# A change to a kernel

A Trainium2 kernel in raw Bass. Each change is traced through the code before it is run; then its result is given, and at the end why.

## The inputs

From the reference program:

~~~python
D_MODEL = 1024
BATCH = 1
SEQ = 256
DEPTH = 2
EPS = 1e-6
ROPE_THETA = 10000.0
NEG_INF = -1e30
D_FF = 2816
N_BRANCH = 3
MIX_WIDTH = 512
MLA_HEADS = 8
MLA_Q_RANK = 256
MLA_KV_RANK = 128
MLA_NOPE = 64
MLA_ROPE = 32
MLA_V = 64
MLA_QK = MLA_NOPE + MLA_ROPE
ATTN_BLOCK_Q = 128
GDN_HEADS = 4
GDN_DK = 128
GDN_DV = 128
GDN_CONV = 4
GDN_CHUNK = 64
MOBA_HEADS = 8
MOBA_DH = 64
MOBA_BLOCK = 256
MOBA_TOPK = 3
MOBA_QCHUNK = 64
IN_SPLITS = (
    MLA_Q_RANK,
    MLA_KV_RANK,
    MLA_ROPE,
    GDN_HEADS * GDN_DK,
    GDN_HEADS * GDN_DK,
    GDN_HEADS * GDN_DV,
    GDN_HEADS,
    GDN_HEADS,
    GDN_HEADS * GDN_DV,
    3 * MOBA_HEADS * MOBA_DH,
    N_BRANCH * D_MODEL,
)
D_IN = sum(IN_SPLITS)
SC_GROUPS = 8
SC_WIDTH = 512
SC_WIDTH_CONV = 3
CF_GROUPS = 8
CF_WIDTH = 512
CF_WIDTH_CONV = 31
EV_IN = 3 * SC_WIDTH + 2 * CF_WIDTH
EV_OUT_IN = SC_WIDTH + CF_WIDTH
LRU_HEADS = 8
LRU_WIDTH = 512
LRU_BLOCK = LRU_WIDTH // LRU_HEADS
LRU_CONV = 4
LRU_C = 8.0
def setup_inputs(seed=0):
    out = dict(first_inputs(seed))
    for name, value in second_inputs(seed + 1).items():
        if name != "x":
            out[name + "_2"] = value
    return out
def setup_inputs(seed=0):
    import zlib
    import numpy as np
    out = dict(_drawn_inputs(seed))
    spreads = {}
    factors = {'ffa_norm': 2.938,
     'mla_cq_norm': 8.0,
     'mla_ckv_norm': 8.0,
     'mla_q_norm': 8.0,
     'mla_k_norm': 8.0,
     'gdn_out_norm': 4.845,
     'moba_q_norm': 8.0,
     'moba_k_norm': 8.0,
     'ffb_norm': 3.761,
     'ev_cf_conv_b_2': 20.542,
     'ev_cf_ln_g_2': 21.388,
     'ev_cf_ln_b_2': 64.0,
     'od_lru_conv_b_2': 200.0,
     'od_lru_ba_2': 200.0,
     'od_lru_bx_2': 200.0,
     'od_q_norm_g_2': 143.672,
     'od_k_norm_g_2': 154.743,
     'ffn_conv_b_2': 64.0,
     'mix_norm_g_2': 2.86,
     'ffn_norm_g_2': 8.0,
     'od_lru_wa_2': 47.504,
     'od_lru_wx_2': 29.104,
     'od_lru_lam_2': 48.304,
     'od_lru_conv_w_2': 8.0}
    for name, (base, spread) in spreads.items():
        noise = np.random.default_rng([zlib.crc32(name.encode()), seed]).standard_normal(out[name].shape)
        drawn = base * np.exp(spread * noise) if base else spread * noise
        out[name] = jnp.asarray(drawn.astype(out[name].dtype))
    for name, factor in factors.items():
        out[name] = (out[name] * factor).astype(out[name].dtype)
    return out
~~~

## The kernel

This version passes the check below. Parts that the changes do not touch are left out, as marked.

~~~python
from contextlib import ExitStack
import numpy as np
import concourse.bass as bass
from concourse import mybir
F32 = mybir.dt.float32
F32R = mybir.dt.float32r
ACT = mybir.ActivationFunctionType
ALU = mybir.AluOpType
AX = mybir.AxisListType
PART = 128
TOK = 256
TT = TOK // PART
DM = 1024
KC = DM // PART
FF = 2816
FT = FF // PART
DEPTH = 2
EPS = 1e-6
NEG = -1e30
UC = 1024
RAW = 3
SLOTS = 6
AHEAD = SLOTS - 1
WARM = 16
MH, MD = 8, 64
LH, LN, LR, LV = 8, 64, 32, 64
LD = LN + LR
QR, KVR = 256, 128
GH, GD, GK = 4, 128, 4
CFK, SCK = 31, 3
TAP_STEP = 4
TAP_ROWS = PART // TAP_STEP
TAP_GROUPS = -(-CFK // TAP_STEP)
UPAD = TOK + TAP_STEP * TAP_GROUPS
USPAN = UPAD - TAP_STEP
DG, DH, DD = 3, 4, 64
DW = DG * DH * DD
# ... lines 38 to 43 stand in the diff
MIX_NORMS = (1, 4)
SUM_NORMS = tuple(sorted(FFN_NORMS + MIX_NORMS))
FFN_UNITS = (("ffa", 0), ("ffb", 0), ("ffa", 1), ("ffb", 1), ("ffn", 0), ("ffn", 1))
RAW_MIXES = (0, 1)
def plan():
    at, n = {}, 0
    def run(name, count):
        nonlocal n
        at[name] = n
        n += count
    for l in range(DEPTH):
        run(("ffa", l), 3 * FT)
        run(("small", l), 4)
        run(("gdn", l), 12)
        run(("z", l), 4)
        run(("moba", l), 12)
        run(("gates_a", l), 8)
        run(("gates_b", l), 8)
        run(("up", l), 3)
        run(("gates_c", l), 8)
        run(("branch", l), 12)
        run(("out", l), 8)
# ... lines 66 to 77 left out
def order():
    seq, pos = [], {}
    def take(name, units):
        pos[name] = len(seq)
        seq.extend(units)
# ... lines 83 to 130 left out
CONST, N_CONST = columns(
    [("ident", 128), ("tri", 128), ("id64", 64), ("m0", 64), ("m0t", 64), ("mt", (LEVELS - 2) * 64), ("causal", 128),
     ("cosm", TT * 32), ("sinm", TT * 32), ("cosl", TT * 16), ("sinl", TT * 16), ("rows", TAP_ROWS)])
LATE, N_LATE = columns([("dneg", 9 * 128), ("wa", 512), ("wx", 512)])
def constants():
    out, late = np.zeros((PART, N_CONST), np.float32), np.zeros((PART, N_LATE), np.float32)
# ... lines 137 to 142 left out
    put("rows", (i % TAP_ROWS == np.arange(TAP_ROWS)[None, :]).astype(np.float32))
# ... lines 144 to 172 left out
class Events:
    def __init__(self, sem, steps):
        self.sem, self.steps, self.done = sem, {s: n for n, s in enumerate(steps)}, 0
# ... lines 176 to 197 left out
def build(nc, stream, params, consts, late_in, x_in, out):
    with ExitStack() as ctx:
        def sb(name, shape, dt=F32):
            return ctx.enter_context(nc.sbuf_tensor(name, shape, dt))
        def sem(name):
            return ctx.enter_context(nc.semaphore(name))
        raw = sb("raw", [PART, RAW, UC])
        w_hi = sb("w_hi", [PART, SLOTS, UC], F32R)
        w_lo = sb("w_lo", [PART, SLOTS, UC], F32R)
        x = sb("x", [PART, KC, TOK])
        tmp = sb("tmp", [PART, KC, TOK])
        a_both = sb("a_both", [PART, 20, 2, TOK], F32R)
        a_hi, a_lo = a_both[:, :, 0, :], a_both[:, :, 1, :]
        par = sb("par", [PART, N_HALVED + N_WHOLE])
        con = sb("con", [PART, N_CONST])
        ones = sb("ones", [PART, PART])
        nhalf = sb("nhalf", [PART, 64])
        sc = sb("sc", [PART, 512])
        diag = sb("diag", [PART, TOK])
        gates = sb("gates", [PART, 24, TOK])
        arena = sb("arena", [PART, 13184])
        ps = ctx.enter_context(nc.psum_tensor("ps", [PART, 8, 512], F32))
# ... lines 220 to 225 left out
        consts_loaded = sem("consts_loaded")
        sq_sum, rrow_ready, gs_ready = sem("sq_sum"), sem("rrow_ready"), sem("gs_ready")
        lo_copied, gu_added = sem("lo_copied"), sem("gu_added")
        xg_hi, xg_ready = sem("xg_hi"), sem("xg_ready")
        x_ready, sq_ready, stat_ready, var_ready = sem("x_ready"), sem("sq_ready"), sem("stat_ready"), sem("var_ready")
        rs_ready, diag_ready, bc_ready = sem("rs_ready"), sem("diag_ready"), sem("bc_ready")
        hn_ready, h_hi_ready, h_ready = sem("hn_ready"), sem("h_hi_ready"), sem("h_ready")
        gate_act, gu_ready, gu_hi_ready, gu_split = sem("gate_act"), sem("gu_ready"), sem("gu_hi_ready"), sem("gu_split")
        conv_in, conv_used = sem("conv_in"), sem("conv_used")
        dve_chain, act_chain, pool_chain = sem("dve_chain"), sem("act_chain"), sem("pool_chain")
        loop_chain = sem("loop_chain")
        cb_ready, conv_ready, silu_th = sem("cb_ready"), sem("conv_ready"), sem("silu_th")
        z_th, zs_ready, m_ready, gate_evac = sem("z_th"), sem("zs_ready"), sem("m_ready"), sem("gate_evac")
        scores_ready, nmax_ready, exp_done, p_ready = sem("scores_ready"), sem("nmax_ready"), sem("exp_done"), sem("p_ready")
        pt_ps, pt_ready, o_ready, o_hi, o_split = sem("pt_ps"), sem("pt_ready"), sem("o_ready"), sem("o_hi"), sem("o_split")
        merge_read, mix_ready, mix_hi, mix_split = sem("merge_read"), sem("mix_ready"), sem("mix_hi"), sem("mix_split")
        pe_ev = [Events(sem("pe_step"), PE_STEPS)]
        dve_ev = [Events(sem("dve_step"), DVE_STEPS)]
        act_ev = [Events(sem("act_step"), ACT_STEPS)]
        pool_ev = [Events(sem("pool_step"), POOL_STEPS)]
        PE, DV, AC, PO = pe_ev[0], dve_ev[0], act_ev[0], pool_ev[0]
        PE2, DV2 = Events(sem("pe_step2"), PE2_STEPS), Events(sem("dve_step2"), DVE2_STEPS)
# ... lines 248 to 254 stand in the diff
        d_scores, d_nmax, d_exp, d_p = sem("d_scores"), sem("d_nmax"), sem("d_exp"), sem("d_p")
        d_ptps, d_pt, d_o, d_hi, d_lo = sem("d_ptps"), sem("d_pt"), sem("d_o"), sem("d_hi"), sem("d_lo")
        def before(t):
            return t - sum(n < t for n in FFN_NORMS)
        def wide_tiles(F):
            return (FT - 3) * (F // FT) + F % FT - 1
        def gate_at(l, i):
            return POS["gates", l] + i if i < EARLY_GATES else POS["late_gates", l] + i - EARLY_GATES
        def fill_at(l, fill):
            kind, i = fill
            return gate_at(l, i) if kind == "g" else POS["branch_gdn", l] + i
        def pair_stats(p):
            return [sc[:, 448 + 16 * p + 4 * i:452 + 16 * p + 4 * i] for i in range(4)]
        def half(name, i=0, n=1):
            lo, _ = HALVED[name]
            return par[:, lo + i:lo + i + n]
        def whole(name, i=0, n=1):
            lo, _ = WHOLE[name]
            return par[:, N_HALVED + lo + i:N_HALVED + lo + i + n]
        def const(name, i=0, n=None):
            lo, hi = CONST[name]
            return con[:, lo + i:(hi if n is None else lo + i + n)]
# ... lines 277 to 281 left out
        def over(ap, n):
            return ap.unsqueeze(2).broadcast_to([PART, ap.shape[1], n])
        def each(ap, n):
            return ap.unsqueeze(1).broadcast_to([PART, n, ap.shape[1]])
# ... lines 286 to 331 left out
        msum, mB = reg(4096, 4, 512), reg(0, 2, 512)
        gh2 = reg(1536, 2, TOK)
        gus = reg(2048, 2, 512)
        rrow = reg(3072, TOK)
        ssum = reg(3328, 2, TOK)
        glo = reg(3840, 2, TOK)
        F2 = 2 * DEPTH * FT
        gflat = gates[:, :, :].rearrange("p a b -> p (a b)")
        late = gflat[:, 0:N_LATE]
        dneg = late[:, 0:9 * 128].rearrange("p (a b) -> p a b", b=3 * 128)
        gr = lambda lo, *d: (gflat[:, lo:lo + int(np.prod(d))] if len(d) == 1 else
                             gflat[:, lo:lo + int(np.prod(d))].rearrange("p (a b) -> p a b", b=d[-1]))
        ub = reg(0, 4, UPAD)
        cf = reg(1152, 4, TOK)
        cx = reg(2176, 4, TOK + SCK - 1)
        csb = reg(3208, 4, TOK)
        ysc = reg(4232, 4, TOK)
        o2 = reg(5256, 8, TOK)
        lnth = reg(7304, 4, TOK)
        ur = reg(8328, 4 * TAP_STEP, USPAN)
        er, er2 = tmp[:, 4, :], tmp[:, 5, :]
        ev_pair = [reg(4232 + 512 * i, 512) for i in range(2)]
# ... lines 354 to 359 stand in the diff
        qkv = reg(3088, TT, 3 * DW)
        Pd = [reg(7696, 3, 384), reg(8848, 3, 384)]
        PTd = [reg(10000, 3, 384), reg(11152, 3, 384)]
        dsq = {"k": reg(10000, TT, DW), "q": reg(10000 + 2 * DW, TT, DW)}
        dil = {"k": qkv[:, :, DW:2 * DW], "q": qkv[:, :, 0:DW]}
        dss = {"k": sc[:, 352:376], "q": sc[:, 376:400]}
        drs = {"k": sc[:, 400:424], "q": sc[:, 424:448]}
        dgain = sc[:, 448:449]
        qTd, kTd = reg(0, 6, TOK), reg(1536, 6, TOK)
        orow = tmp[:, 0, :]
        thr, thi, aa = gr(2200, 4, TOK), gr(3224, 4, TOK), gr(4248, 4, TOK)
        tqb, gin = tmp[:, 0:4, :], tmp[:, 4:8, :]
        block = ctx.enter_context(nc.Block())
        @block.sync
        def _(sp):
            g0 = N_HALVED + WHOLE["ffa", 0][0]
            sp.dma_start(par[:, g0:g0 + KC], params[:, g0:g0 + KC]).then_inc(gain_loaded, 16)
            for i in range(2):
                sp.dma_start(x[:, 2 * i:2 * i + 2, :], x_in[:, 2 * i:2 * i + 2, :]).then_inc(x_loaded[i], 16)
            sp.dma_start(raw[:, 1, :], stream[1]).then_inc(raw_loaded[1], 16)
            sp.dma_start(raw[:, 2, :], stream[2]).then_inc(raw_loaded[2], 16)
            def load(u):
                sp.wait_ge(split_ready, u - RAW + 1)
                sp.dma_start(raw[:, u % RAW, :], stream[STREAM[u]]).then_inc(raw_loaded[u % RAW], 16)
            def load_ffn(n0):
                for u in range(max(n0, RAW), n0 + 4):
                    load(u)
                if n0 == 0:
                    sp.dma_start(con[:], consts).then_inc(consts_loaded, 16)
                with sp.Fori(0, FT - 2) as r:
                    for i, shift in enumerate((1, 1, -2)):
                        u = n0 + 4 + i
                        sp.wait_ge(split_ready, 3 * r + u - RAW + 1)
                        sp.dma_start(raw[:, u % RAW, :], stream[bass.ds(3 * r + u + shift, 1)].rearrange("o p n -> (o p) n")
                                     ).then_inc(raw_loaded[u % RAW], 16)
# ... lines 395 to 405 stand in the diff
                load_ffn(n0)
# ... lines 407 to 413 stand in the diff
                sp.dma_start(out[:, c, :], x[:, c, :]).then_inc(stored, 16)
            sp.wait_ge(stored, 16 * KC)
            sp.wait_ge(late_loaded, 16)
        @block.scalar
        def _(act):
            chain = [0]
            def link(ins):
                chain[0] += 1
                ins.then_inc(act_chain, 1)
                act.wait_ge(act_chain, chain[0])
            def split(u, j=0):
                if u >= UNITS:
                    return
                act.wait_ge(raw_loaded[u % RAW], 16 * (u // RAW + 1 + 2 * j))
                if u >= SLOTS:
                    act.wait_ge(unit_used, u - SLOTS + 1 + 6 * j)
                nc.scalar.activation(w_hi[:, u % SLOTS, :], raw[:, u % RAW, :], ACT.Copy).then_inc(hi_ready, 1)
            def norm(t):
                for c in range(KC):
                    act.wait_ge(x_ready, 8 * (t - 1) + c + 1)
                    nc.scalar.activation(tmp[:, c, :], x[:, c, :], ACT.Square).then_inc(sq_ready, 1)
                for c in range(KC):
# ... lines 436 to 544 left out
            def attention(l, kind, chunk, scale, rs=None):
                n0 = 8 * l + 4 * kind
                for j in range(4):
                    for f in FILLS[kind][j][0]:
# ... lines 549 to 554 left out
                    f, = FILLS[kind][j][1]
# ... lines 556 to 561 left out
                f = LAST_FILL[kind]
# ... lines 563 to 565 left out
            def mixer(l):
# ... lines 567 to 616 left out
                def moba_split(*units):
                    for i in units:
# ... lines 619 to 722 left out
                    v = ps[0:LD, b:b + 2, :].rearrange("p b (h t) -> p (b h) t", t=TOK)
                    if gain is None:
                        nc.scalar.activation(o, v, ACT.Copy).then_inc(*AC.sig(l, name))
                    else:
                        nc.scalar.activation(o, v, ACT.Copy, scale=gain).then_inc(*AC.sig(l, name))
                attention(l, 1, 8, None, sc[:, 192:208])
                for dp in range(4):
                    split(POS["branch_mla", l] + dp + AHEAD)
                    if dp:
                        mix_high(l, dp - 1)
                mix_high(l, 3)
                for k in range(KC):
                    split(POS["out", l] + k + AHEAD)
            def mix_high(l, dp):
                act.wait_ge(mix_ready, 4 * l + dp + 1)
                nc.scalar.activation(a_hi[:, 2 * dp:2 * dp + 2, :], msum[:, dp, :].rearrange("p (a b) -> p a b", b=TOK), ACT.Copy).then_inc(mix_hi, 1)
            def current_tap(F, p, j=0):
                lo = HALVED["fconv", (F - F2) // FT][0] + 4 * ((F - F2) % FT)
                w = par[:, lo + 2:lo + 3] if isinstance(j, int) else par[:, bass.ds(lo + 2 + 8 * j, 1)]
                b = par[:, lo + 3:lo + 4] if isinstance(j, int) else par[:, bass.ds(lo + 3 + 8 * j, 1)]
                act.wait_ge(gs_ready, F + 1 + 2 * j)
                nc.scalar.activation(gh2[:, p, :], gus[:, p, 0:TOK], ACT.Identity, scale=w, bias=b).then_inc(conv_in, 1)
# ... lines 745 to 754 stand in the diff
                        e = nc.scalar.activation(cf[:, i, :], bank(2 + p, (i % 2) * TOK, (i % 2 + 1) * TOK), ACT.Identity,
                                                 scale=0.5, bias=whole("cfbias", i))
                    e.then_inc(*AC2.sig(0, f"cf{p}"))
                for i in range(4):
                    u = n0 + 8 + 2 * i
                    if i < 3:
                        split(u + AHEAD)
                    if i in (1, 2):
                        conv_out(i - 1)
                    split(u + 1 + AHEAD)
                    if i == 2:
                        split(u + 2 + AHEAD)
                        for p in range(2):
                            act.wait_ge(*DV2.at(0, f"cen{p}"))
                            nc.scalar.activation(flat(tmp[:, 2 * p:2 * p + 2, :]), flat(cf[:, 2 * p:2 * p + 2, :]), ACT.Square
                                                 ).then_inc(*AC2.sig(0, f"lnsq{p}"))
                b0, e0 = n0 + 16, POS["ev_out"]
                split(b0 + AHEAD)
                split(b0 + 1 + AHEAD)
                def ysc_high(q):
                    act.wait_ge(b_read, q + 1)
                    nc.scalar.activation(a_hi[:, 8 + 2 * q:10 + 2 * q, :], o2[:, 2 * q:2 * q + 2, :], ACT.Copy).then_inc(*AC2.sig(0, f"ysc_hi{q}"))
# ... lines 777 to 791 left out
            def odd():
# ... lines 793 to 802 left out
                def dil_split(*units):
                    for i in units:
# ... lines 805 to 893 left out
            for l in range(DEPTH):
# ... lines 895 to 900 left out
                if l:
                    lo, hi = HALVED["cfconv"]
                    for j in range(TAP_STEP):
                        act.dma_start(wrep[TAP_ROWS * j:TAP_ROWS * (j + 1), :, :],
                                      params[:, lo:hi].rearrange("(q c) n -> c q n", c=TAP_ROWS)).then_inc(taps_loaded, 16)
                ffn(POS["ffb", l], F); F += FT
            for i, mix in enumerate((even, odd)):
# ... lines 908 to 918 left out
        def _(pool):
# ... lines 920 to 954 left out
            n_taps = 4 * TAP_STEP * TAP_GROUPS
            pool.wait_ge(mix_ready, 4 * DEPTH)
            nc.gpsimd.memset(wcomp, 0.0).then_inc(taps_set, 1)
            pool.wait_ge(taps_loaded, 16 * TAP_STEP)
            pool.wait_ge(taps_set, 1)
            for j in range(TAP_STEP):
                r, m = slice(TAP_ROWS * j, TAP_ROWS * (j + 1)), len(range(j, CFK, TAP_STEP))
                for i in range(4):
                    o = wcomp[r, TAP_STEP * TAP_GROUPS * i:TAP_STEP * TAP_GROUPS * (i + 1)].rearrange("p (q g) -> p q g", g=TAP_GROUPS)
                    nc.gpsimd.tensor_copy(o[:, :, 0:m], wrep[r, :, CFK * i + j:CFK * (i + 1):TAP_STEP]).then_inc(taps_set, 1)
            pool.wait_ge(taps_set, 1 + 4 * TAP_STEP)
            for c in range(4):
                part = slice(n_taps // 4 * c, n_taps // 4 * (c + 1))
                nc.gpsimd.tensor_tensor(wtap[:, part, :], each(const("rows"), n_taps // 4), over(wcomp[:, part], TAP_ROWS), ALU.mult
# ... lines 969 to 979 left out
        def _(dve):
# ... lines 981 to 991 left out
            def split(u, j=0):
                if u >= UNITS:
                    return
                dve.wait_ge(hi_ready, u + 1 + 6 * j)
                V.tensor_tensor(w_lo[:, u % SLOTS, :], raw[:, u % RAW, :], w_hi[:, u % SLOTS, :], ALU.subtract
                                ).then_inc(split_ready, 1)
            def update(t, units, factor, gain=None, mixer=None):
                for c in range(KC):
                    if c < KC - 2:
                        dve.wait_ge(bank_done, 3 * (t - 1) + c // 2 + 1)
                    else:
                        dve.wait_ge(unit_used, units)
                    V.scalar_tensor_tensor(x[:, c, :], bank(c // 2, (c % 2) * TOK, (c % 2 + 1) * TOK), factor, x[:, c, :],
                                           ALU.mult, ALU.add).then_inc(x_ready, 1)
                    if mixer is not None and c >= 2:
                        mixer_low(mixer, t, c - 2)
                if gain:
                    for c in range(KC):
                        gained_low(t, c, gain)
                    square_sums(t)
            def square_sums(t):
                dve.wait_ge(sq_ready, 8 * t + 8)
                link(V.tensor_tensor(tmp[:, 0:4, :], tmp[:, 0:4, :], tmp[:, 4:8, :], ALU.add))
                V.tensor_tensor(ssum, tmp[:, 0:2, :], tmp[:, 2:4, :], ALU.add).then_inc(sq_sum, 1)
            def variance(t, b=6):
# ... lines 1017 to 1026 stand in the diff
                    dve.wait_ge(gain_loaded, 16)
                    dve.wait_ge(x_loaded[c // 2], 16)
                else:
                    dve.wait_ge(x_ready, 8 * (t - 1) + c + 1)
                V.scalar_tensor_tensor(a_lo[:, c, :], x[:, c, :], whole(gain, c), a_hi[:, c, :], ALU.mult, ALU.subtract
                                       ).then_inc(h_ready, 1)
            def norm(t, gain):
                variance(t)
                scales(t)
                def low(c):
                    dve.wait_ge(h_hi_ready, 8 * t + c + 1)
                    V.tensor_tensor(a_lo[:, c, :], tmp[:, c, :], a_hi[:, c, :], ALU.subtract).then_inc(h_ready, 1)
                for c in range(KC):
                    V.scalar_tensor_tensor(tmp[:, c, :], x[:, c, :], whole(gain, c), bank(7, 0, TOK), ALU.mult, ALU.mult
                                           ).then_inc(hn_ready, 1)
                    if c >= 2:
                        low(c - 2)
                low(KC - 2)
                low(KC - 1)
            def scaled_narrow(p, u_end):
                dve.wait_ge(unit_used, u_end)
                V.tensor_tensor(gus[:, p, :].rearrange("p (a b) -> p a b", b=TOK), bank(4 + 2 * p).rearrange("p (a b) -> p a b", b=TOK),
# ... lines 1049 to 1058 left out
            def mix_norm(l, t):
# ... lines 1060 to 1065 left out
                scales(t)
# ... lines 1067 to 1092 left out
            def ffn(n0, F0, t, conv=False):
# ... lines 1094 to 1128 left out
                scales(t)
# ... lines 1130 to 1163 left out
            def score_max(g, scale, rs=None):
# ... lines 1165 to 1167 left out
                link(V.tensor_tensor(v, v, const("causal").unsqueeze(1).unsqueeze(1).broadcast_to([PART, 2, 2, 128]), ALU.add))
# ... lines 1169 to 1202 left out
            def attention(l, kind, chunk, scale, rs=None):
                n0 = 8 * l + 4 * kind
                if kind:
                    score_max(n0, scale, rs)
                for j in range(4):
                    first, (second,) = FILLS[kind][j]
                    if j < 3:
                        normalise(n0 + j)
                    if j or kind:
                        for f in first:
                            split(fill_at(l, f) + AHEAD)
                    if kind == 0 and j == 0:
# ... lines 1215 to 1217 left out
                    if kind == 0 and j == 0:
# ... lines 1219 to 1222 left out
                    if kind == 0 and j == 2:
                        normalise(n0 + 3)
                    if kind == 0 and j in (1, 2):
                        rope_tables(l, j)
                    if kind and j:
# ... lines 1228 to 1230 left out
                    if kind and j == 2:
                        normalise(n0 + 3)
                    if kind:
                        merge(l, 2 * j)
                o_low(n0 + 3, chunk + 3)
                split(fill_at(l, LAST_FILL[kind]) + AHEAD)
                if kind:
# ... lines 1238 to 1241 left out
            def rope_tables(l, j):
                for name in (("mlaq", "mlak")[j - 1],):
                    gain = whole((name, l), LN, LR).rearrange("p (s d) -> p s d", s=2).unsqueeze(1).broadcast_to([PART, TT, 2, 16])
                    for o, tab in zip(tabs[name], ("cosl", "sinl")):
                        n = tick(V.tensor_tensor(o.rearrange("p t (s d) -> p t s d", s=2),
                                                 const(tab).rearrange("p (t d) -> p t d", t=TT).unsqueeze(2).broadcast_to([PART, TT, 2, 16]),
# ... lines 1248 to 1266 left out
            def mixer(l):
# ... lines 1268 to 1283 left out
                beta, sp, g = sc[:, 104:112], sc[:, 232:240], sc[:, 240:248]
                def latents(p):
                    if p < 0:
# ... lines 1287 to 1290 left out
                        log1p(sc[:, 64:72], sp, sc[:, 248:256], sc[:, 256:264], sc[:, 264:272])
                        link(V.scalar_tensor_tensor(sp, sc[:, 32:40], 0.0, sp, ALU.max, ALU.add))
                        ea = sc[:, 56:60]
                        tick(V.scalar_tensor_tensor(g[:, 0:4], sp[:, 0:4], -1.0, ea, ALU.mult, ALU.mult))
                        V.scalar_tensor_tensor(g[:, 4:8], sp[:, 4:8], -1.0, ea, ALU.mult, ALU.mult).then_inc(*DV.sig(l, "g"))
# ... lines 1296 to 1333 left out
                def moba_split(*units):
                    for i in units:
# ... lines 1336 to 1348 left out
                for name in ("mobaq", "mobak"):
                    gain = whole((name, l), 0, MD).rearrange("p (s d) -> p s d", s=2).unsqueeze(1).broadcast_to([PART, TT, 2, 32])
                    for o, tab in zip(mtabs[name], ("cosm", "sinm")):
                        tick(V.tensor_tensor(o.rearrange("p t (s d) -> p t s d", s=2),
                                             const(tab).rearrange("p (t d) -> p t d", t=TT).unsqueeze(2).broadcast_to([PART, TT, 2, 32]),
# ... lines 1354 to 1409 left out
                def moba_step(m):
                    if m == 1:
                        dve.wait_ge(*AC.at(l, "mobasq"))
                        for q, r in enumerate((sA, sB)):
# ... lines 1414 to 1486 left out
                V.tensor_tensor(O, O, over(sc[:, 152:160], 128), ALU.mult).then_inc(*DV.sig(l, "on"))
# ... lines 1488 to 1508 left out
                for o, tab in zip(rP, tabs["mlaq"]):
                    n = tick(V.tensor_tensor(o.rearrange("p (t h d) -> p t h d", t=TT, d=LR), qr, tab.unsqueeze(2).broadcast_to([PART, TT, LH, LR]), ALU.mult))
# ... lines 1511 to 1517 left out
                V.tensor_tensor(kl[:, :, LN:LD].rearrange("p (t h) d -> p t h d", t=TT), kr.unsqueeze(2).broadcast_to([PART, TT, LH, LR]),
                                halves(rk).unsqueeze(3).broadcast_to([PART, TT, LH, LR]), ALU.mult).then_inc(*DV.sig(l, "mlak"))
# ... lines 1520 to 1525 left out
                link(V.tensor_scalar(sc[:, 192:208], sc[:, 192:208], LD ** -0.5, None, ALU.mult))
                attention(l, 1, 8, None, sc[:, 192:208])
                for dp in range(4):
                    split(POS["branch_mla", l] + dp + AHEAD)
                    merge(l, 8 + dp)
                    dve.wait_ge(mix_hi, 4 * l + dp + 1)
                    V.tensor_tensor(a_lo[:, 2 * dp:2 * dp + 2, :], msum[:, dp, :].rearrange("p (a b) -> p a b", b=TOK), a_hi[:, 2 * dp:2 * dp + 2, :],
                                    ALU.subtract).then_inc(mix_split, 1)
                for k in range(KC):
                    split(POS["out", l] + k + AHEAD)
            def taps2(F, p, j=0):
                lo = HALVED["fconv", (F - F2) // FT][0] + 4 * ((F - F2) % FT)
                w = [par[:, lo + k:lo + k + 1] if isinstance(j, int) else par[:, bass.ds(lo + k + 8 * j, 1)] for k in range(2)]
                dve.wait_ge(conv_in, F - F2 + 1 + 2 * j)
                V.scalar_tensor_tensor(gh2[:, p, 1:], gus[:, p, 0:TOK - 1], w[1], gh2[:, p, 1:], ALU.mult, ALU.add
                                       ).then_inc(loop_chain2, 1)
                dve.wait_ge(loop_chain2, F - F2 + 1 + 2 * j)
                V.scalar_tensor_tensor(gh2[:, p, 2:], gus[:, p, 0:TOK - 2], w[0], gh2[:, p, 2:], ALU.mult, ALU.add
                                       ).then_inc(conv_used, 1)
            def gating2(F, p, j=0):
                dve.wait_ge(gate_act, F + 1 + 2 * j)
                V.scalar_tensor_tensor(a2[:, p, :], th2[:, p, :], 1.0, gh2[:, p, :], ALU.add, ALU.mult
# ... lines 1548 to 1559 stand in the diff
                n0 = POS["ev_in"]
# ... lines 1561 to 1574 stand in the diff
                def short_in(i):
                    dve.wait_ge(unit_used, n0 + 10 + 2 * i)
                    b = EV_BANK[4 + i]
                    V.tensor_tensor(csb[:, i, :], bank(b, 0, TOK), er2, ALU.mult).then_inc(sc_copy, 1)
                    dve.wait_ge(sc_copy, i + 1)
                    V.tensor_tensor(cx[:, i, SCK - 1:], csb[:, i, :], bank(b, TOK, 512), ALU.mult
                                    ).then_inc(pair_read, 1)
                n = [0] * 4
                b0, e0 = n0 + 16, POS["ev_out"]
                def short_taps(q):
                    for k in range(SCK):
                        for i in (2 * q, 2 * q + 1):
                            w = whole("scconv", SCK * i + k)
                            if k == 0:
                                dve.wait_ge(pair_read, 5 + i)
                                n[i] = tick(V.tensor_scalar(ysc[:, i, :], cx[:, i, 0:TOK], w, None, ALU.mult))
                            else:
                                need(n[i])
                                n[i] = tick(V.scalar_tensor_tensor(ysc[:, i, :], cx[:, i, k:k + TOK], w, ysc[:, i, :], ALU.mult, ALU.add))
                def short_scaled(q):
                    need(n[2 * q + 1])
                    n[2 * q] = n[2 * q + 1] = tick(V.tensor_tensor(ysc[:, 2 * q:2 * q + 2, :], ysc[:, 2 * q:2 * q + 2, :], each(er, 2), ALU.mult))
# ... lines 1597 to 1637 left out
                dve.wait_ge(*PE2.at(0, "lnbc"))
                for p in range(2):
                    for i in (2 * p, 2 * p + 1):
                        n[i] = tick(V.scalar_tensor_tensor(cf[:, i, :], cf[:, i, :], half("lng", i), bank(4, 0, TOK), ALU.mult, ALU.mult))
                    for i in (2 * p, 2 * p + 1):
                        need(n[i])
                        e = V.tensor_scalar(cf[:, i, :], cf[:, i, :], half("lnb", i), None, ALU.add)
                        if i % 2:
                            e.then_inc(*DV2.sig(0, f"yb{p}"))
                        else:
                            tick(e)
                for p in range(2):
                    dve.wait_ge(*AC2.at(0, f"lnth{p}"))
                    V.scalar_tensor_tensor(flat(o2[:, 4 + 2 * p:6 + 2 * p, :]), flat(lnth[:, 2 * p:2 * p + 2, :]), 1.0,
                                           flat(cf[:, 2 * p:2 * p + 2, :]), ALU.add, ALU.mult).then_inc(*DV2.sig(0, f"o2_{p}"))
                for p in range(2):
                    dve.wait_ge(*AC2.at(0, f"o2_hi{p}"))
                    V.tensor_tensor(a_lo[:, 12 + 2 * p:14 + 2 * p, :], o2[:, 4 + 2 * p:6 + 2 * p, :], a_hi[:, 12 + 2 * p:14 + 2 * p, :],
                                    ALU.subtract).then_inc(*DV2.sig(0, f"o2_lo{p}"))
                for k in range(2, 8):
                    split(POS["ev_out"] + k + AHEAD)
            def odd(t):
# ... lines 1660 to 1666 stand in the diff
                for q in range(4):
                    dve.wait_ge(unit_used, n0 + 2 * q + 2)
                    o = lx[:, 2 * q:2 * q + 2, LK - 1:] if q < 2 else lg[:, 2 * q - 4:2 * q - 2, :]
                    V.tensor_tensor(o, bank(OD_BANK[q]).rearrange("p (a b) -> p a b", b=TOK), each(orow, 2), ALU.mult).then_inc(lru_copy, 1)
                    if q:
                        split(n0 + 2 * q + AHEAD); split(n0 + 2 * q + 1 + AHEAD)
                    if q < 2:
                        dve.wait_ge(lru_copy, q + 1)
                        for k in range(LK):
                            for i in (2 * q, 2 * q + 1):
                                w = whole("lruconv", LK * i + k)
                                if k == 0:
                                    n[i] = tick(V.tensor_scalar(xc[:, i, :], lx[:, i, 0:TOK], w, whole("lrubias", i), ALU.mult, ALU.add))
                                    continue
                                need(n[i])
                                e = V.scalar_tensor_tensor(xc[:, i, :], lx[:, i, k:k + TOK], w, xc[:, i, :], ALU.mult, ALU.add)
                                if (k, i) == (LK - 1, 3):
                                    e.then_inc(*DV2.sig(0, "xc"))
                                else:
                                    n[i] = tick(e)
                d0 = POS["dil_in"]
                split(d0 + AHEAD)
# ... lines 1689 to 1692 left out
                sp = sc[:, 296:300]
                log1p(sc[:, 292:296], sp, sc[:, 248:252], sc[:, 256:260], sc[:, 264:268])
                link(V.scalar_tensor_tensor(sp, sc[:, 284:288], 0.0, sp, ALU.max, ALU.add))
                V.tensor_scalar(sp, sp, -4.0, None, ALU.mult).then_inc(*DV2.sig(0, "sp4"))
# ... lines 1697 to 1802 left out
            for i, (mix, end) in enumerate(((even, POS["ev_out"] + 8), (odd, POS["od_out"] + 6))):
# ... lines 1804 to 1814 left out
        def _(pe):
# ... lines 1816 to 1827 left out
            def ffn_spread(t):
                pe.wait_ge(diag_ready, t + 1)
                mm(bank(5, 0, TOK), ones[:], diag[:]).then_inc(bc_ready, 1)
# ... lines 1831 to 1837 left out
            def mix_spread(t):
                pe.wait_ge(diag_ready, t + 1)
                mm(bank(7, 0, TOK), ones[:], diag[:]).then_inc(bc_ready, 1)
            def norm(t):
# ... lines 1842 to 1848 left out
                mm(bank(7, 0, TOK), ones[:], diag[:]).then_inc(bc_ready, 1)
# ... lines 1850 to 1984 left out
            def attention(l, kind, q, k, v, lead):
                n0 = 8 * l + 4 * kind
# ... lines 1987 to 2002 left out
                def pv(j):
                    g = n0 + j
                    pe.wait_ge(pt_ready, g + 1)
                    if g == n0 and kind == 0:
# ... lines 2007 to 2018 left out
                for j in range(4):
                    for f in FILLS[kind][j][0]:
                        fill(l, f)
                    if j < 3:
                        if kind and j == 1:
# ... lines 2024 to 2026 left out
                    for f in FILLS[kind][j][1]:
                        fill(l, f)
                    pv(j)
                fill(l, LAST_FILL[kind])
            def mixer(l, t):
                ev = lambda s, st: pe.wait_ge(*s.at(l, st))
# ... lines 2033 to 2037 left out
                for i in range(12):
                    if i == 4:
                        ev(DV, "g")
# ... lines 2041 to 2047 left out
                ev(AC, "cn")
                ev(DV, "cumcp")
# ... lines 2050 to 2061 left out
                ev(AC, "gsq")
# ... lines 2063 to 2069 left out
                ev(DV, "c_lo")
                for b in range(8):
                    i = mm(bank(6 + b // 4, 128 * (b % 4), 128 * (b % 4) + 128), sc[:, 240 + b:241 + b].broadcast_to([PART, 128]), const("tri"))
# ... lines 2073 to 2085 left out
                ev(DV, "A")
                blocks(2, lambda o, tt, h: nc.tensor.transpose(o, A[:, 4 * tt + h, :], ident), "AT")
                ev(DV, "gvar")
                blocks(0, lambda o, tt, h: nc.tensor.transpose(o, vT(tt, h), ident), "vtok")
                ev(DV, "Et")
                blocks(6, lambda o, tt, h: nc.tensor.transpose(o, kT(tt, h), ident), "ktok")
                ev(AC, "AT")
                blocks(2, lambda o, tt, h: mm(o, qT(tt, h), kT(tt, h)), "QK")
                ev(DV, "kgd")
                z_unit(0)
                z_unit(1)
                ev(DV, "QK")
                pe.wait_ge(m_ready, 3 * l + 3)
                blocks(4, lambda o, tt, h: nc.tensor.transpose(o, QK[:, 4 * tt + h, :], ident), "QKT")
                ev(DV, "vb")
                ev(DV, "XT0")
# ... lines 2102 to 2106 left out
                for m in range(1, LEVELS - 1):
                    ev(PO, ("ATM", m))
                    if m > 1:
                        ev(DV, ("X", m - 1))
# ... lines 2111 to 2115 left out
                    ev(AC, ("U", m))
                    if m > 1:
                        ev(DV, ("T", m - 1))
                    small(2, lambda o, r, b: mm(o, XTh[r, b, :], U[r, b, :]), ("X", m),
                          halves if m < LEVELS - 2 else halves[0::2])
                    if m == 1:
                        ev(AC, "QKT")
                    small(4, lambda o, r, b: mm(o, U[r, b, :], XTh[r, b, :]), ("T", m))
                m = LEVELS - 1
                ev(DV, ("X", m - 1))
# ... lines 2126 to 2129 left out
                ev(AC, ("U", m))
                ev(DV, ("T", m - 1))
# ... lines 2132 to 2134 left out
                ev(DV, ("T", LEVELS - 1))
# ... lines 2136 to 2139 left out
                ev(DV, "vn0")
                four(3, lambda o, h: mm(o, kgd[:, h, :], VN[:, h, :]), "S1")
                ev(AC, "wT")
                four(2, lambda o, h: mm(o, QKT[:, h, :], VN[:, h, :]), "ob0")
                gate_unit(l, 5)
                ev(DV, "S1")
# ... lines 2146 to 2153 left out
                ev(DV, "mobaqk")
                ev(AC, "O0")
                moba_turn(1, "mobakT")
                ev(DV, "vn1")
                four(0, lambda o, h: mm(o, QKT[:, 4 + h, :], VN[:, 4 + h, :]), "ob1")
                gate_unit(l, 6)
                ev(DV, "O1")
                moba_turn(0, "mobaT")
                gate_unit(l, 7)
                def state_turn():
                    ev(DV, "on")
# ... lines 2165 to 2169 left out
                ev(AC, "mobaT")
# ... lines 2171 to 2176 left out
                ev(DV, "c_lo")
# ... lines 2178 to 2208 left out
                ev(AC, "qcopy")
                gate_unit(l, EARLY_GATES + 1)
                ev(DV, "qrope")
                turned("qT0", ql, 4, 0)
                ev(AC, "vcopy")
                turned("qT1", ql, 2, 4)
                ev(DV, "mlak")
                turned("kT0", kl, 0, 0)
                gate_unit(l, EARLY_GATES + 2)
                ev(AC, "kT0")
                attention(l, 1, lambda n: qTl[:, n, :], lambda n: kTl[:, n, :], lambda tt, n: vl[:, tt, 64 * n:64 * n + 64],
                          (lambda: gate_unit(l, EARLY_GATES + 3), lambda: turned("kT1", kl, 4, 4)))
                pe.wait_ge(o_split, 8 * l + 8)
                for dp in range(4):
                    branch_unit(l, 8 + dp)
                for k in range(KC):
                    pe.wait_ge(mix_split, 4 * l + k // 2 + 1)
                    km(POS["out", l] + k, k, k == 0, k == KC - 1)
            def even(t):
                n0 = POS["ev_in"]
                def pair_unit(i):
                    b = EV_BANK[i]
                    if i >= 5:
                        pe.wait_ge(pair_read, i - 2)
                    if i == 0:
                        fm_pair(n0, b, t)
                        return
                    for q in range(2):
# ... lines 2237 to 2243 stand in the diff
                            for q in range(TAP_STEP):
                                b, r = TAP_STEP * i + q, slice(TAP_ROWS * q, TAP_ROWS * (q + 1))
                                e = mm(ps[r, 2 + p, (i % 2) * TOK:(i % 2 + 1) * TOK], wtap[:, TAP_GROUPS * b + g, :],
                                       ur[:, b, TAP_STEP * g:TAP_STEP * g + TOK], start=(g == 0 and i % 2 == 0),
                                       stop=(g == TAP_GROUPS - 1), skip_group_check=True)
                    e.then_inc(*PE2.sig(0, f"cf{p}"))
                def b_unit(i):
                    pe.wait_ge(pair_read, 6)
                    fm(n0 + 16 + i, bank(6 + i // 2, (i % 2) * TOK, (i % 2 + 1) * TOK))
                for i in range(5):
                    pair_unit(i)
                pe.wait_ge(taps_set, 5 + 4 * TAP_STEP)
                conv(0)
                pair_unit(5)
                conv(1)
                pair_unit(6)
                for i in range(4):
                    pe.wait_ge(*AC2.at(0, f"cf{i // 2}"))
                    e = mm(bank(4, 0, TOK), ones[:], cf[:, i, :], start=(i == 0), stop=(i == 3))
                e.then_inc(*PE2.sig(0, "mean"))
                pair_unit(7)
                for c in range(4):
# ... lines 2266 to 2276 left out
                pe.wait_ge(pair_read, 8)
# ... lines 2278 to 2385 left out
            for i, mix in enumerate((even, odd)):
# ... lines 2387 to 2390 left out
def kernel(**inputs):
# ... lines 2392 to 2394 left out
    stream = np.zeros((UNITS, PART, UC), np.float32)
# ... lines 2396 to 2442 left out
    params = np.zeros((PART, N_HALVED + N_WHOLE), np.float32)
# ... lines 2444 to 2482 left out
    args = [nc.dram_tensor(k, v.shape, F32, kind="ExternalInput").ap() for k, v in arrays.items()]
    args.append(nc.dram_tensor("out", (PART, KC, TOK), F32, kind="ExternalOutput").ap())
# ... lines 2485 to 2487 left out
~~~

## The check

Each version is built for the chip and then run in the instruction-level simulator with its race detector on. The run must end, and the outputs must be finite and agree with the reference within bounds. A version can fail by a data race, a semaphore race, a deadlock, NaN or inf, wrong values, a read of memory that it has not written, or a refusal by the build. The simulator fills memory that was never written with NaN and refuses most reads of bytes that still belong to an earlier tile.

## Change 1, to the kernel above

~~~diff
--- before.py
+++ after.py
@@ -38,6 +38,7 @@
 LK = 4
 SMALL = QR + KVR + LR + 2 * GH
 LEVELS = 7
+EV_SPLITS = ((0, 1, 2), (3, 4), (5, 6), (7,))
 OD_BANK = (4, 6, 7, 0)
 EV_BANK = (4, 6, 7, 0, 1, 7, 0, 1)
 FFN_NORMS = (0, 2, 3, 5, 6, 7, 8, 9)
@@ -248,7 +249,7 @@
         AC2, PO2 = Events(sem("act_step2"), ACT2_STEPS), Events(sem("pool_step2"), POOL2_STEPS)
         late_loaded, loop_chain2 = sem("late_loaded"), sem("loop_chain2")
         taps_loaded, taps_set = sem("taps_loaded"), sem("taps_set")
-        u_spread = [sem(f"u_spread{i}") for i in range(2)]
+        u_stored, u_spread = [sem(f"u_stored{i}") for i in range(2)], [sem(f"u_spread{i}") for i in range(2)]
         ev_scaled = sem("ev_scaled")
         cf_th, sc_copy, pair_read, b_read = sem("cf_th"), sem("sc_copy"), sem("pair_read"), sem("b_read")
         lru_copy, dil_copy = sem("lru_copy"), sem("dil_copy")
@@ -354,6 +355,7 @@
         wtap = gr(0, 4 * TAP_STEP * TAP_GROUPS, TAP_ROWS)
         wrep = gr(4096, TAP_STEP, 4 * CFK)
         wcomp = gr(4592, 4 * TAP_STEP * TAP_GROUPS)
+        upad = nc.dram_tensor("upad", (4 * PART, UPAD), F32, kind="Internal").ap()
         lx = reg(0, 4, TOK + LK - 1)
         lg = reg(1040, 4, TOK)
         xc = reg(2064, 4, TOK)
@@ -395,11 +397,11 @@
                 for u in range(n0 + 3 * FT - 2, n0 + 3 * FT):
                     load(u)
             def spread_u(p):
-                sp.wait_ge(pair_read, 2 * p + 2)
+                sp.wait_ge(u_stored[p], 16)
                 for j in range(TAP_STEP):
-                    for q in range(TAP_STEP):
-                        sp.dma_start(ur[TAP_ROWS * j:TAP_ROWS * (j + 1), 8 * p + q:8 * p + 8:TAP_STEP, :],
-                                     ub[TAP_ROWS * q:TAP_ROWS * (q + 1), 2 * p:2 * p + 2, j:j + USPAN]).then_inc(u_spread[p], 16)
+                    sp.dma_start(ur[TAP_ROWS * j:TAP_ROWS * (j + 1), 8 * p:8 * p + 8, :],
+                                 upad.rearrange("(b c) s -> c b s", c=TAP_ROWS)[:, 8 * p:8 * p + 8, j:j + USPAN]
+                                 ).then_inc(u_spread[p], 16)
             ev = POS["ev_in"]
             starts = sorted(POS[k] for k in FFN_UNITS)
             for n0, end in zip(starts, starts[1:] + [UNITS]):
@@ -407,7 +409,7 @@
                 for u in range(n0 + 3 * FT, end):
                     load(u)
                     for p in range(2):
-                        if u == ev + 11 + 4 * p:
+                        if u == ev + 13 + 4 * p:
                             spread_u(p)
             for c in range(KC):
                 sp.wait_ge(x_ready, 8 * (NORMS - 1) + c + 1)
@@ -745,10 +747,18 @@
             def even():
                 n0 = POS["ev_in"]
                 split(n0 - 1 + AHEAD)
-                for i in range(4):
-                    split(n0 + 2 * i + AHEAD); split(n0 + 2 * i + 1 + AHEAD)
+                def store_u(p):
+                    act.wait_ge(pair_read, 2 * p + 2)
+                    act.dma_start(upad.rearrange("(i p) s -> p i s", p=PART)[:, 2 * p:2 * p + 2, :], ub[:, 2 * p:2 * p + 2, :]
+                                  ).then_inc(u_stored[p], 16)
+                for i, units in enumerate(EV_SPLITS):
+                    if i == 2:
+                        store_u(0)
+                    for k in units:
+                        split(n0 + k + AHEAD)
                     act.wait_ge(ev_scaled, i + 1)
                     nc.scalar.activation(lnth[:, i, :], ev_pair[i % 2][:, TOK:512], ACT.Tanh, scale=0.5).then_inc(cf_th, 1)
+                store_u(1)
                 def conv_out(p):
                     act.wait_ge(*PE2.at(0, f"cf{p}"))
                     for i in (2 * p, 2 * p + 1):
@@ -1017,10 +1027,12 @@
                 dve.wait_ge(stat_ready, t + 1)
                 V.tensor_scalar(sc[:, 2:4], bank(b, 0, 2), 1.0 / DM, EPS, ALU.mult, ALU.add).then_inc(var_ready, 1)
             def scales(t):
+                diagonals(t)
+                dve.wait_ge(bc_ready, t + 1)
+            def diagonals(t):
                 dve.wait_ge(rs_ready, t + 1)
                 V.tensor_scalar(diag[:, 0:128], ident, sc[:, 4:5], None, ALU.mult)
                 V.tensor_scalar(diag[:, 128:256], ident, sc[:, 5:6], None, ALU.mult).then_inc(diag_ready, 1)
-                dve.wait_ge(bc_ready, t + 1)
             def gained_low(t, c, gain):
                 dve.wait_ge(h_hi_ready, 8 * t + c + 1)
                 if t == 0:
@@ -1548,12 +1560,15 @@
                                        ).then_inc(loop_chain, 1)
                 dve.wait_ge(loop_chain, F + 1 + 2 * j)
                 V.tensor_tensor(gu2[:, p, :], a2[:, p, :], gus[:, p, TOK:512], ALU.mult).then_inc(gu_ready, 1)
-            def token_factors(t, n0, rr):
+            def token_factors(t, n0, rr, early):
                 split(n0 - 1 + AHEAD)
                 split(n0 + AHEAD)
                 variance(t, 5)
                 split(n0 + 1 + AHEAD)
-                scales(t)
+                diagonals(t)
+                if early:
+                    split(n0 + 2 + AHEAD)
+                dve.wait_ge(bc_ready, t + 1)
                 V.tensor_copy(rr, bank(5, 0, TOK)).then_inc(rrow_ready, 1)
                 dve.wait_ge(rrow_ready, FFN_NORMS.index(t) + 1)
             def even(t):
@@ -1561,14 +1576,15 @@
                 tick(V.memset(ub[:, :, 0:CFK - 1], 0.0))
                 tick(V.memset(ub[:, :, TOK + CFK - 1:], 0.0))
                 tick(V.memset(cx[:, :, 0:SCK - 1], 0.0))
-                token_factors(t, n0, er)
+                token_factors(t, n0, er, True)
                 link(V.tensor_tensor(er2, er, er, ALU.mult))
                 for i in range(4):
                     dve.wait_ge(unit_used, n0 + 2 * i + 2)
                     V.tensor_tensor(ev_pair[i % 2].rearrange("p (a b) -> p a b", b=TOK),
                                     bank(EV_BANK[i]).rearrange("p (a b) -> p a b", b=TOK), each(er, 2), ALU.mult).then_inc(ev_scaled, 1)
                     if i:
-                        split(n0 + 2 * i + AHEAD); split(n0 + 2 * i + 1 + AHEAD)
+                        for k in EV_SPLITS[i]:
+                            split(n0 + k + AHEAD)
                     dve.wait_ge(cf_th, i + 1)
                     V.scalar_tensor_tensor(ub[:, i, CFK - 1:TOK + CFK - 1], lnth[:, i, :], 1.0, ev_pair[i % 2][:, 0:TOK], ALU.add, ALU.mult
                                            ).then_inc(pair_read, 1)
@@ -1660,7 +1676,7 @@
                 n0 = POS["lru_in"]
                 link(V.memset(lx[:, :, 0:LK - 1], 0.0))
                 V.tensor_scalar(sc[:, 284:288], whole("lam", 0, 4), -1.0, None, ALU.mult).then_inc(*DV2.sig(0, "lamz"))
-                token_factors(t, n0, orow)
+                token_factors(t, n0, orow, False)
                 V.tensor_tensor(diag[:, 0:DD], whole("dilq", 0, DD), whole("dilk", 0, DD), ALU.mult)
                 V.tensor_tensor(diag[:, DD:2 * DD], whole("dilq", 0, DD), whole("dilk", 0, DD), ALU.mult).then_inc(*DV2.sig(0, "dg"))
                 n = [0] * 4
@@ -2237,7 +2253,7 @@
                         fm(n0 + 2 * i + q, bank(b, q * TOK, (q + 1) * TOK), middle=None if i > 1 else
                            (lambda: ffn_stat(t)) if q == 0 else (lambda: ffn_spread(t)))
                 def conv(p):
-                    pe.wait_ge(u_spread[p], 16 * TAP_STEP ** 2)
+                    pe.wait_ge(u_spread[p], 16 * TAP_STEP)
                     pe.wait_ge(pair_read, 4)
                     for i in (2 * p, 2 * p + 1):
                         for g in range(TAP_GROUPS):
~~~

### Trace

1. The hunks, in order.
- `EV_SPLITS` is a new constant regrouping units 0..7.
- `u_stored` adds two semaphores.
- `upad` is a new DRAM tensor, (512, 288) F32.
- `spread_u` now waits on `u_stored[p]` and issues 4 DMAs from `upad` instead of 16 from `ub`. Its call points move from `ev+11+4p` to `ev+13+4p`.
- ACT `even` adds `store_u` and regroups its splits.
- `scales` is divided into `diagonals` plus the `bc_ready` wait.
- `token_factors` gains `early`, which moves one split.
- DVE `even` uses `EV_SPLITS`; `odd` passes `False`.
- PE `conv` waits for 64 instead of 256.

2. Does the path through DRAM give the same `ur`? TAP_GROUPS is 8, UPAD = 256+32 = 288 and USPAN = 284. The store uses `"(i p) s -> p i s"`, so row 128i+p holds `ub[p, i]`. The load uses `"(b c) s -> c b s"` with c = 32, so row 32b+c. With b = 4i+q this is partition 32q+c of group i. The old code put `ub[32q+c, i]` at b = 8p+q and 8p+q+4 for i = 2p and 2p+1, which is the same map. For p=1, j=3, columns 3:287 lie inside 288 and b runs 8..15, rows 256..511, exactly what `store_u(1)` writes (i = 2, 3). Values and bounds agree.

3. Are all the stored bytes written? The DVE memsets cover columns 0:30 and 286:288, and `ub[:, i, CFK - 1:TOK + CFK - 1]` covers 30:286. `store_u(p)` waits `pair_read` 2p+2, raised by the writes to groups up to 2p+1. The memsets precede those on DVE, before `link(V.tensor_tensor(er2, er, er, ALU.mult))`. The bodies of `tick` and `link` on DVE are left out; the ACT `link` shown waits for its chain count. The old SP reads of columns 0:287 relied on the same `pair_read` value, and their consumer has changed engine. No unwritten column reaches `upad`.

4. Can a spread read `upad` before the store has landed? The Trainium skill's page on DMA bandwidth and descriptors says queue placement does not order two DMAs, and that only the full completion increment means the data has landed. `u_stored[p]` has a single DMA giving 16, and SP waits 16 before issuing its loads. Separate semaphores for p=0 and p=1 keep the counts apart. Each `u_spread[p]` receives 4×16 = 64, and PE waits `16 * TAP_STEP` = 64, the full total, so no partial count can satisfy it.

5. Who later overwrites `ub`, and who held `ur` before? Overwriters of `ub` (for example `lx = reg(0, ...)`) come after PE's convolution. The chain is store, `u_stored`, SP loads, `u_spread`, PE `conv`, then `cf`, so the store's read of `ub` is covered. Writes into `ur` start later than before and still follow `pair_read` through ACT's wait and `u_stored`. Ordering is at least as strong.

6. Are the DMA operands legal? `ur[32j:32j+32, 8p:8p+8, :]` takes its partitions from dim 0 alone and later dims stay in the row; likewise `ub[:, 2p:2p+2, :]`. The reordering is on the DRAM side. Both move F32 to F32 without a cast, from ACT and SP. Last dims are contiguous. The descriptor count is at most a few hundred in all, far from the skill's limit of 65,535 per engine. `upad` occupies no SBUF.

7. Do ACT and DVE split the same units? ACT's printed order is n0-1, then 0,1,2 | 3,4 | 5,6 | 7 (each +AHEAD, 5). DVE does n0-1, n0, n0+1 and early n0+2 in `token_factors`, then 3,4 at i=1, 5,6 at i=2, 7 at i=3. Both reach n0+12, and ACT's next is n0+8+5 = n0+13. The sequence has no gap.

8. Does the early split deadlock? Unit n0+7 needs on ACT `unit_used` ≥ n0+7-6+1 = n0+2, so units up to n0+1. PE's `fm_pair` is finished before the middle of n0+2, where `ffn_stat` runs; DVE has already passed `variance` at the early split. SP's load of n0+7 needs `split_ready` n0+5, met after n0+4 is split. ACT issues the high half before `ev_scaled` 1. PE's `ffn_spread`, in the middle of n0+3, needs `diag_ready`, and `diagonals` comes before the split. Nothing in the circle waits for `bc_ready`.

9. The next trips.
- i=1: ACT's n0+8 and n0+9 need `unit_used` n0+3 and n0+4, given by PE's pair 1. DVE then finishes both low halves, waits `cf_th` 2 and raises `pair_read` to 2.
- i=2: ACT waits `pair_read` 2, which needs nothing ACT has yet to do: its tanh 1 is already issued. Then n0+10 and n0+11 need `unit_used` n0+5 and n0+6, from PE pair 2, whose weights were split in `token_factors`.
- i=3: n0+12 needs n0+7, from pair 3; unit n0+7 is already split. `store_u(1)` waits `pair_read` 4, following tanh 3. All close.

10. Do the later spread points block SP? Loading ev+13 needs `split_ready` ev+11, through unit ev+10, which i=2 provides before `conv(0)`. `u_stored[0]` depends only on `pair_read` 2. Loading ev+17 needs ev+15, through unit ev+14. ACT splits ev+13 and ev+14 at `unit_used` n0+8 and n0+9, both met by pair unit 4, before its first `conv_out`. PE reaches `conv(1)` only after pair 5. DVE's splits of those two units stand in the left-out lines; `short_in(0)` needs only n0+10, also available then. The printed lines show no circle.

11. Does `odd` change? `diagonals`, then the `bc_ready` wait, with `early` false, is the old instruction order. The other users of `scales` also keep their sequence. Slot reuse for unit n0+7 is guarded by ACT's `unit_used` wait and DVE's `hi_ready` wait.

12. Weighing: the riskiest new access is the SP load from `upad`, closed by `sp.wait_ge(u_stored[p], 16)`. The remaining uncertainty is the left-out DVE split order before `conv(1)`, which the shown counts leave ample room for. The forecast is a pass.

Verdict before the run: it passes the check (chance of passing: 86 in 100).

### Result

The version passed the check. It also gave the right result on a Trainium2 chip.

## Why change 1 passed

A near version failed with a semaphore race:

~~~text
SemaphoreRace: Activation (I-2592) increments semaphore 176:u_stored from 16 to 32 and is not ordered after SP (I-593)'s wait for it >= 16, which can be met by Activation (I-2577) (incremented it to 16) and also by this update: on hardware the wait may pass after either.
~~~

From that version to this one:

~~~diff
--- before.py
+++ after.py
@@ -250,5 +250,5 @@
         late_loaded, loop_chain2 = sem("late_loaded"), sem("loop_chain2")
         taps_loaded, taps_set = sem("taps_loaded"), sem("taps_set")
-        u_stored, u_spread = sem("u_stored"), [sem(f"u_spread{i}") for i in range(2)]
+        u_stored, u_spread = [sem(f"u_stored{i}") for i in range(2)], [sem(f"u_spread{i}") for i in range(2)]
         ev_scaled = sem("ev_scaled")
         cf_th, sc_copy, pair_read, b_read = sem("cf_th"), sem("sc_copy"), sem("pair_read"), sem("b_read")
@@ -398,5 +398,5 @@
                     load(u)
             def spread_u(p):
-                sp.wait_ge(u_stored, 16 * (p + 1))
+                sp.wait_ge(u_stored[p], 16)
                 for j in range(TAP_STEP):
                     sp.dma_start(ur[TAP_ROWS * j:TAP_ROWS * (j + 1), 8 * p:8 * p + 8, :],
@@ -751,5 +751,5 @@
                     act.wait_ge(pair_read, 2 * p + 2)
                     act.dma_start(upad.rearrange("(i p) s -> p i s", p=PART)[:, 2 * p:2 * p + 2, :], ub[:, 2 * p:2 * p + 2, :]
-                                  ).then_inc(u_stored, 16)
+                                  ).then_inc(u_stored[p], 16)
                 for i, units in enumerate(EV_SPLITS):
                     if i == 2:
~~~

The place most easily broken is the new trip through DRAM. ACT stores halves of `ub` into `upad` twice, and SP loads each half back into `ur`. Nothing orders the second store's increment after SP's first wait or after the first store's increment: ACT never waits for the first store, the wait in `store_u(1)` is `act.wait_ge(pair_read, 2 * p + 2)`, which is DVE's progress, and the loads that ACT's earlier splits need, up to unit `ev + 12`, are issued by SP before `spread_u(0)`.

The line that keeps it right is `sp.wait_ge(u_stored[p], 16)`, fed by a store that raises `u_stored[p]` alone. Each semaphore gets one DMA, so 16 can only mean that this half has landed.

The near version had one `u_stored` and waited for `16 * (p + 1)`. Its message says that the ACT increment from 16 to 32 is not ordered after SP's wait for at least 16, which either update can meet. The differing lines are the semaphore list, the wait and the `.then_inc`.

The rule stands in the Trainium skill's DMA page: a DMA's 16 comes from engines that finish independently, so two in-flight DMAs sharing a semaphore can fill a count before the first has landed. The page asks for one semaphore per in-flight slot. A stale `ur` from the near version on a chip is not run.

`u_spread[p]` still collects four DMAs, safely, because PE waits for the full 64.

The trace in hindsight. The forecast was right. Step 4 decided it: it held that only the full increment means landed data, and that separate semaphores keep the two stores' counts apart, which is what the near run shows.

Step 6 is false in "at most a few hundred in all". Each of the ten DMAs has 256 runs (128×2 for a store, 32×8 for a spread), so 2560 in all; the limit of 65,535 per engine is still far off.

Steps 3 and 10 named left-out lines: the bodies of `tick` and `link`, and DVE's later splits. The pass settles for this build that neither produced a fault or deadlock.

To carry over. When a copy is staged through DRAM in several DMAs that may be in flight together, check that each partial wait has a semaphore raised only by the DMA it stands for, or that every increment it does not count is ordered after the wait or after the increments it counts. A shared semaphore is sound where the wait takes the full total of all its DMAs.
